# A change to a kernel

A Trainium2 kernel in raw Bass. Each change is traced through the code before it is run; then its result is given, and at the end why.

## The inputs

From the reference program:

~~~python
D_MODEL = 1024
BATCH = 1
SEQ = 256
DEPTH = 2
DEC_BATCH = 8
DEC_SEQ = 1
PAST_LEN = 2048
PAGE_SIZE = 128
N_EVEN = (DEPTH + 1) // 2
N_ODD = DEPTH // 2
MIX_WIDTH = D_MODEL
HG_HEADS = 4
HG_DK = 128
HG_DV = MIX_WIDTH // 2 // HG_HEADS
GLA_HEADS = 4
GLA_DV = MIX_WIDTH // 2 // GLA_HEADS
GLA_DK = GLA_DV // 2
GLA_RANK = 16
GLA_GATE_NORM = 16.0
ML_HEADS = 4
ML_DV = MIX_WIDTH // ML_HEADS
ML_DK = ML_DV // 2
CONV_W = 4
ML_QK = 2 * ML_HEADS * ML_DK
D_FF_DENSE = 2816
D_FF_EXPERT = 3584
N_EXPERTS = 8
TOP_K = 2
CHUNK = 64
EPS = 1e-5
ALPHA = (2.0 * DEPTH) ** 0.25
BETA = (8.0 * DEPTH) ** -0.25
EVEN_WIDTHS = (HG_HEADS * HG_DK, HG_HEADS * HG_DK, HG_HEADS * HG_DV, HG_HEADS * HG_DV,
               GLA_HEADS * GLA_DK, GLA_HEADS * GLA_DK, GLA_HEADS * GLA_DV, GLA_HEADS * GLA_DV,
               GLA_RANK)
EVEN_IN = (2 * HG_HEADS * HG_DK + 2 * HG_HEADS * HG_DV + 2 * GLA_HEADS * GLA_DK
           + 2 * GLA_HEADS * GLA_DV + GLA_RANK)
F32 = jnp.float32
~~~

The reference program's inputs, by name, type and shape:

~~~text
x_prompt: float32 [1, 256, 1024]
x_sample: float32 [8, 1, 1024]
state_hgrn: float32 [1, 8, 4, 128, 128]
state_gla: float32 [1, 8, 4, 64, 128]
state_mlstm_C: float32 [1, 8, 4, 128, 256]
state_mlstm_n: float32 [1, 8, 4, 128]
state_mlstm_m: float32 [1, 8, 4]
state_mlstm_conv: float32 [1, 8, 3, 1024]
w_in_even: float32 [1, 1024, 3600]
hg_lower_bounds: float32 [2, 512]
w_gk: float32 [1, 16, 256]
b_gk: float32 [1, 256]
gn_hg: float32 [1, 128]
gn_gla: float32 [1, 128]
w_out_even: float32 [1, 1024, 1024]
w1_dense: float32 [1, 1024, 2816]
w3_dense: float32 [1, 1024, 2816]
w2_dense: float32 [1, 2816, 1024]
w_in_odd: float32 [1, 1024, 3080]
b_gate_odd: float32 [1, 8]
conv_w: float32 [1, 4, 1024]
conv_b: float32 [1, 1024]
hn_w: float32 [1, 1024]
w_out_odd: float32 [1, 1024, 1024]
w_router: float32 [1, 1024, 8]
w1_moe: float32 [1, 8, 1024, 3584]
w3_moe: float32 [1, 8, 1024, 3584]
w2_moe: float32 [1, 8, 3584, 1024]
ln1_g: float32 [2, 1024]
ln1_b: float32 [2, 1024]
ln2_g: float32 [2, 1024]
ln2_b: float32 [2, 1024]
~~~

## The kernel

This version passes the check below. Parts that the changes do not touch are left out, as marked.

~~~python
import concourse.bass as bass
from concourse import mybir
from contextlib import ExitStack
import numpy as np
F32 = mybir.dt.float32
F32R = mybir.dt.float32r
I32 = mybir.dt.int32
U32 = mybir.dt.uint32
ALU = mybir.AluOpType
ACT = mybir.ActivationFunctionType
AX = mybir.AxisListType
P = 128
D = 1024
KD = D // P
NP_ = 256
NS = 8
# ... lines 17 to 30 left out
MH = 4
MDV = 256
ML_SCALE = 128 ** -0.5
GLA_SCALE = GLA_DK ** -0.5
NE = 8
FE = 3584 // P
CAP = P
MAXPASS = -(-N // CAP)
TT = [(0, P), (P, P), (2 * P, NS)]
RING = 4
BLK = 512
NBLK = FE * P // BLK
GPJ = 3 * FE
NSPLIT = 4
W13_AT, W2_AT, ORDER = [], [], []
for _b in range(NBLK + 1):
    if _b < NBLK:
        W13_AT.append(len(ORDER))
        ORDER += [(_w, _b, _k) for _k in range(KD // 2) for _w in ("w1", "w3")]
    if _b > 0:
        W2_AT.append(len(ORDER))
        ORDER += [("w2", _b - 1, _f) for _f in range(BLK // P)]
# ... lines 53 to 65 stand in the diff
SBUF_TOP, SBUF_LOW = 229344, 4224
ARENA_AT = SBUF_TOP - 4 * ARENA
SLOT = 3072
IN0 = [*range(0, 4), *range(20, 24), *range(4, 8), 16, 17, *range(24, 28), 18, 19, *range(12, 16), *range(8, 12)]
HF, GK, HI, GV, HQ, GQ, HGATE, GGATE = (0, 16, 20, 24, 4, 18, 8, 12)
OUT0_ORDER = [4, 5, 6, 7, 0, 1, 2, 3]
IN1_LOADS = [(0, 4), (8, 9), (1, 5), (2, 3), (10, 11), (6,), (12, 13), (7,), (14, 15), (16, 17), (18, 19), (20, 21), (22, 23)]
IN1 = [i for l in IN1_LOADS for i in l]
QK1 = [i for i in IN1 if i < 2 * MH]
V1, OG1 = 8, 16
PAIRS = NS // 2
HAHEAD = 3
TOKENS_AT = 14848
# ... lines 79 to 96 left out
def decoder_step(nc, A):
    ctx = ExitStack()
    with ctx:
# ... lines 100 to 107 left out
        def sem(name):
            return ctx.enter_context(nc.semaphore(name))
# ... lines 110 to 126 left out
        state = in_arena("state", [P, STATE], F32, ARENA - STATE)
        arena = in_arena("arena", [P, ARENA], F32, 0)
# ... lines 129 to 141 left out
        cur = [0]
        def region(cols, rows=P):
            a = cur[0]
            cur[0] += cols
            assert cur[0] <= ARENA - STATE, cur[0]
            return arena[0:rows, a:a + cols]
# ... lines 148 to 158 left out
        S = region(KT * P).rearrange("p (j n) -> p j n", j=KT)
# ... lines 160 to 171 left out
        v0 = state[:, 6144:6144 + HV * N].rearrange("p (j n) -> p j n", j=HV)
        S0 = state[:, 0:6144].rearrange("p (j b n) -> p j b n", j=KT, b=NS)
        vrow = gate0[0:NS].rearrange("p j n -> p (j n)")[:, 0:D]
        vb = arena[:, VB_AT:VB_AT + NS * KT * P].rearrange("p (b j n) -> p b j n", b=NS, j=KT)
# ... lines 176 to 188 left out
        cur[0] = 0
        hT = region(FD * N).rearrange("p (f n) -> p f n", f=FD)
        sil = region(2 * N).rearrange("p (a n) -> p a n", a=2)
        cur[0] = 0
        us = region(KD * 4 * NS).rearrange("p (j r b) -> p j r b", j=KD, r=4)
        tail = region(KD * 3).rearrange("p (j t) -> p j t", j=KD)
        ucsg = region(5 * N)
        uc = ucsg[:, 0:3 * N].rearrange("p (a n) -> p a n", a=3)
        sg = ucsg[:, 3 * N:5 * N].rearrange("p (a n) -> p a n", a=2)
        vrow1 = ucsg[0:NS, 0:D]
        qkf = region(KD * N)
        qk = qkf.rearrange("p (j n) -> p j n", j=KD)
        ogf = region(KD * N)
        og = ogf.rearrange("p (j n) -> p j n", j=KD)
        vtokf = region(2 * D)
        vtok = vtokf.rearrange("p (a n) -> p a n", a=2)
        Dkf = region(2 * 384)
        Dk = Dkf.rearrange("p (a n) -> p a n", a=2)
# ... lines 207 to 214 stand in the diff
        Cout = region(2 * 257).rearrange("p (a n) -> p a n", a=2)
        acol = region(2 * MH).rearrange("p (s h) -> p s h", s=2)
        fwb = region(MH * 3 * NS).rearrange("p (h w b) -> p h w b", h=MH, w=3)
        n0 = region(MH * NS).rearrange("p (h b) -> p h b", h=MH)
        ki = region(MH * NS).rearrange("p (h b) -> p h b", h=MH)
        qns = region(2 * MH * NS).rearrange("p (i h b) -> p i h b", i=2, h=MH)
        kv = region(MH * 2 * NS).rearrange("p (h v b) -> p h v b", h=MH, v=2)
        qs = region(MH * NS).rearrange("p (h b) -> p h b", h=MH)
        dens = region(MH * NS).rearrange("p (h b) -> p h b", h=MH)
        hssq = region(KD * NS).rearrange("p (j b) -> p j b", j=KD)
        stds = region(MH * NS).rearrange("p (h b) -> p h b", h=MH)
        rows = region(5 * N, MH).rearrange("p (i n) -> p i n", i=5)
# ... lines 227 to 229 left out
        assert cur[0] <= TOKENS_AT, cur[0]
        v1 = SQ
        hsq = v1
        Cs = state[:, 0:8192].rearrange("p (h b n) -> p h b n", h=MH, b=NS)
        h1 = R
        cur[0] = 0
# ... lines 236 to 258 left out
        yh = in_arena("yh", [P, D], F32R, -(-cur[0] // 8) * 8)
        yl = in_arena("yl", [P, D], F32R, -(-cur[0] // 8) * 8 + D)
        yrow = in_arena("yrow", [P, D], F32, -(-cur[0] // 8) * 8 + 2 * D + N)
        GT = in_arena("GT", [P, N], F32R, -(-cur[0] // 8) * 8 + 2 * D)
# ... lines 263 to 273 left out
        xh_ready, xl_ready = sem("xh_ready"), sem("xl_ready")
# ... lines 275 to 277 left out
        psum_ready = sem("psum_ready")
# ... lines 279 to 303 left out
        vrow1_ready, vrow1_stored, vb1_loaded = sem("vrow1_ready"), sem("vrow1_stored"), [sem(f"vb1_loaded{b}") for b in range(NS)]
        qn_ready, kv_ready, cnew_ready = sem("qn_ready"), sem("kv_ready"), sem("cnew_ready")
        cout_ready, hs_ready, hcs_ready, hssq_ready, stds_ready = (sem("cout_ready"), sem("hs_ready"), sem("hcs_ready"),
                                                                   sem("hssq_ready"), sem("stds_ready"))
        hc_ready, hsq_ready, hstd_ready, y1_ready = sem("hc_ready"), sem("hsq_ready"), sem("hstd_ready"), sem("y1_ready")
        xtok_ready, route1, route2, sel_ready, more_ready = (sem("xtok_ready"), sem("route1"), sem("route2"),
                                                             sem("sel_ready"), sem("more_ready"))
        racc_ready = sem("racc_ready")
        token_ready, slot_psum, slot_ready = sem("token_ready"), sem("slot_psum"), sem("slot_ready")
        row_ready, rows_stored, zero_stored, row_clear, row_loaded = (sem("row_ready"), sem("rows_stored"), sem("zero_stored"),
                                                                      sem("row_clear"), sem("row_loaded"))
        sum_at_ready, y_added = sem("sum_at_ready"), sem("y_added")
        g_ready, xg_psum, gathered, xgh_ready, xgl_ready = (sem("g_ready"), sem("xg_psum"), sem("gathered"),
                                                            sem("xgh_ready"), sem("xgl_ready"))
        granule_used, whi_ready, wlo_ready = sem("granule_used"), sem("whi_ready"), sem("wlo_ready")
        silE_ready, hb_ready, t_psum, hTh_ready, hT_ready = (sem("silE_ready"), sem("hb_ready"), sem("t_psum"),
                                                             sem("hTh_ready"), sem("hT_ready"))
# ... lines 321 to 327 stand in the diff
        for s in range(0, 28, 2):
            assert IN0[s + 1] == IN0[s] + 1
            loads.append(("w_in0", IN0[s], 2))
        for i in range(0, 8, 3):
            loads.append(("w_out0", i, min(3, 8 - i)))
        loads += [("w13", i, 1) for i in range(FD)]
        for i in range(0, FD, 3):
            loads.append(("w2", i, min(3, FD - i)))
        for l in IN1_LOADS:
            loads.append(("w_in1", l[0], len(l)))
        for i in range(0, 8, 3):
            loads.append(("w_out1", i, min(3, 8 - i)))
        LS = {(n, i): s for s, (n, i, _) in enumerate(loads)}
# ... lines 341 to 355 left out
        behind1 = {3: ["gg"], 5: [("vt1", 0)], 7: ["acol", "fw", ("bc", 0), ("bc", 1)], 8: [("kt1", 0), ("sc1", 0)],
                   9: [("kt1", 1), ("sc1", 1), ("ns", 0), ("vt1", 1)], 10: [("en", 0), ("num", 0), ("den", 0)], 11: [("C", 0), ("ns", 1)],
                   12: [("en", 1), ("num", 1), ("den", 1)], 13: [("hm", 0), ("bc", 2), ("tns", 0)],
                   14: [("kt1", 2), ("sc1", 2), ("C", 1)], 15: [("vt1", 2), ("ns", 2), ("hv", 0)],
                   16: [("en", 2), ("num", 2), ("den", 2)], 17: [("bc", 3), ("kt1", 3), ("sc1", 3), ("hm", 1)],
                   18: [("vt1", 3), ("tns", 1), ("ns", 3), ("C", 2)], 19: [("en", 3), ("num", 3), ("den", 3)],
                   20: [("vs1", 0), ("vs1", 1), ("hv", 1), "qn", ("tns", 2)], 21: [("C", 3), ("hm", 2), ("tns", 3)],
# ... lines 363 to 367 left out
        J = {n: i for i, n in enumerate(jobs)}
        NJOB = len(jobs)
        assert len(J) == NJOB
# ... lines 371 to 385 left out
        def shift_bank(n):
            return bank[J[("mix", n, 1)] % 8]
# ... lines 388 to 392 left out
        def wait_tile_used(eng, g):
            name = tiles[g][2]
            if name[0] != "w2":
                eng.wait_ge(psum_ready, J[name] + 1)
            elif name[1] < FD - 2:
                eng.wait_ge(w2_used, name[1] + 1)
            else:
                eng.wait_ge(psum_ready, J[("mix", 1, KD - 1)] + 1)
        def wait_h_free(eng, f):
            if f < KD:
                eng.wait_ge(psum_ready, J[("h3", FD - 1)] + 1)
            else:
                eng.wait_ge(w2_used, f - KD + 1)
        def see(eng, name):
            eng.wait_ge(psum_ready, J[name] + 1)
            return bank[J[name] % 8]
        def freed(name):
            return bank_free[J[name] % 8]
        def wait_taken(eng, name):
            eng.wait_ge(bank_free[J[name] % 8], J[name] // 8 + 1)
# ... lines 413 to 430 left out
        def _(sp):
            for i in range(2):
                c = slice(KD // 2 * i, KD // 2 * (i + 1))
                sp.dma_start(X[:, c, :], A["x"][:, c, :]).then_inc(x_loaded[i], 16)
            def load(s):
# ... lines 436 to 438 left out
                width = A[name].shape[2]
                step = MH if name == "w_in1" and i < MH and n == 2 and i != 2 else 1
                sp.dma_start(ring[:, s % RING, 0:n * width].rearrange("p (t f) -> p t f", t=n),
                             A[name][i:i + step * (n - 1) + 1:step].rearrange("t p f -> p t f")).then_inc(slot_loaded[s % RING], 16)
            sp.dma_start(ring[:, 0, 0:D], A["w_in0"][IN0[0]]).then_inc(first_tile_loaded, 16)
            sp.dma_start(ring[:, 0, D:2 * D], A["w_in0"][IN0[1]]).then_inc(slot_loaded[0], 16)
            load(1)
            sp.dma_start(con[:], A["con"]).then_inc(small_loaded, 16)
            sp.dma_start(vec[:], A["vec"]).then_inc(small_loaded, 16)
            sp.dma_start(wgr[:], A["w_gr"]).then_inc(small_loaded, 16)
            sp.dma_start(wgk[:], A["w_gk"]).then_inc(small_loaded, 16)
            sp.dma_start(wgate[:], A["w_gate"]).then_inc(small_loaded, 16)
            sp.dma_start(wrout[:], A["w_router"]).then_inc(small_loaded, 16)
            sp.dma_start(bgate[:], A["b_gate"]).then_inc(small_loaded, 16)
            sp.dma_start(m0[:], A["m0"]).then_inc(small_loaded, 16)
            for s in range(2, NL):
                load(s)
            def expert(job, row0, first=False):
                for f in range(FE):
                    if first and f < RING:
                        wait_slot_used(sp, NL + f - RING)
                    else:
                        sp.wait_ge(wlo_ready, job * GPJ + 3 * (f - RING + 1))
                    sp.dma_start(ring[:, (NL + f) % RING, :],
                                 A["w_moe"][bass.ds(row0 + f, 1)].rearrange("t p f -> p (t f)"))\
                      .then_inc(slot_loaded[(NL + f) % RING], 16)
            expert(0, 0, first=True)
            with sp.Fori(1, NE) as e:
                expert(e, e * FE)
            sp.wait_ge(more_ready, 1)
            more = sp.value_load(nmore[0:1, 0:1], min_val=0, max_val=MAXPASS - 1)
            with sp.If(more > 0):
                with sp.Fori(1, more + 1) as p:
                    with sp.Fori(0, NE) as e:
                        expert(p * NE + e, e * FE)
        @block.tensor
        def _(pe):
# ... lines 476 to 483 left out
            def done(ins):
                ins.then_inc(psum_ready, 1)
# ... lines 486 to 493 left out
            def projection(first, last, stage):
                for g in range(first, last):
                    out = job(tiles[g][2])[:, 0:N]
                    pe.wait_ge(low_ready, g + 1)
                    for n, c in enumerate(OUT0_ORDER if stage == 1 else range(KD)):
                        if g == first:
                            pe.wait_ge(xl_ready, KD * stage + n + 1)
# ... lines 501 to 511 left out
            def projection_by_inputs(first, last, stage):
                outs = [job(tiles[g][2])[:, 0:N] for g in range(first, last)]
                pe.wait_ge(low_ready, last)
# ... lines 515 to 521 left out
                for c in range(KD):
                    w = slice(c * P, (c + 1) * P)
                    pe.wait_ge(xh_ready, KD * stage + c + 1)
                    for g, out in zip(range(first, last), outs):
                        pe.matmul(out, whi[:, g % NSPLIT, w], hi[:, c, :], start=(c == 0), stop=False)
                        pe.matmul(out, wlo[:, g % NSPLIT, w], hi[:, c, :], start=False, stop=False)
                    pe.wait_ge(xl_ready, KD * stage + c + 1)
                    for g, out in zip(range(first, last), outs):
# ... lines 530 to 536 left out
            for c in range(KD):
                pe.wait_ge(xl_ready, c + 1)
# ... lines 539 to 561 left out
            def turned_values(m):
                last = (HI if m < 2 else GV) + 2 * (m % 2) + 1
                wait_taken(pe, ("z", last))
# ... lines 565 to 735 left out
            def centred_sum(n, k):
                pe.wait_ge(r_ready, KD * n + k + 1)
                return pe.matmul(bank[J[("mean", n)] % 8][:, 0:N], ones, R[:, k, :], start=(n == 1 and k == 2),
                                 stop=(k == KD - 1))
            def square_sum_of(n, k, start=False, stop=False):
                pe.wait_ge(sq_ready, squares_at(n, k))
                return pe.matmul(bank[J[("var", n)] % 8][:, 0:N], ones, SQ[:, k, :], start=start, stop=stop)
# ... lines 743 to 748 left out
            def out_projection(first, stage, n):
                if n == 2:
                    pe.wait_ge(low_ready, first + 1)
                    out = bank[J[("mix", 2, 0)] % 8][:, 0:N]
                    pe.wait_ge(bank_free[J[("mix", 2, 0)] % 8], J[("mix", 2, 0)] // 8)
# ... lines 754 to 765 left out
                for i, c in enumerate(OUT0_ORDER if stage == 1 else range(KD)):
# ... lines 767 to 769 left out
                    if i == 5:
                        pe.wait_ge(dsum_ready, n // 2 + 1)
                        pe.matmul(bank[J[("mean", n)] % 8][:, 0:N], ones, SQ[:, 7, :], start=True, stop=False)
                done(mm)
                pe.wait_ge(sqsum_ready, n + 1)
                pe.matmul(bank[J[("var", n)] % 8][:, 0:N], ones, SQ[:, 0, :], start=True, stop=False)
                done(centred_sum(n, 7))
                done(square_sum_of(n, 7, stop=True))
            def layernorm():
# ... lines 779 to 781 left out
                mm.then_inc(psum_ready, 1)
# ... lines 783 to 785 left out
                mm.then_inc(psum_ready, 1)
# ... lines 787 to 824 left out
            for k in range(2):
                mm = pe.matmul(bank[J[("var", 1)] % 8][:, 0:N], ones, SQ[:, k, :], start=False, stop=(k == 1))
# ... lines 827 to 867 left out
            def weighted_values(h):
# ... lines 869 to 873 left out
                for v in range(2):
                    c0 = h * MDV + v * P
# ... lines 876 to 882 left out
            def final_state(h):
                pe.wait_ge(kw_ready, h + 1)
                out = job(("C", h))
                for s in range(2):
                    pe.matmul(out[:, 0:MDV], kw[:, h % 2, s, :], vtok[:, s, h * MDV:(h + 1) * MDV],
                              start=(s == 0), stop=(s == 1))
                for s in range(2):
                    mm = pe.matmul(out[:, MDV:MDV + 1], kw[:, h % 2, s, :], one, start=(s == 0), stop=(s == 1))
                done(mm)
            def state_products(p):
                out = job(("ns", p))
                for h in range(MH):
                    mm = pe.matmul(out[32 * h:32 * h + 32, :], qk[:, h, N - 32:N], Cs[:, h, 2 * p:2 * p + 2, :], start=True, stop=True)
                done(mm)
            def turned_state_products(p):
                wait_taken(pe, ("ns", p))
                turned_products(("tns", p), nsb[:, p % 2, :])
# ... lines 900 to 1045 left out
            def hidden(j, b, first=0, last=KD // 2):
                g0_ = W13_AT[b]
                for kp in range(first, last):
# ... lines 1049 to 1064 left out
            def down(j, b, first=0, end=8):
# ... lines 1066 to 1069 left out
                last = b == NBLK - 1
                for step in range(first, end):
# ... lines 1072 to 1074 left out
                    mm = split_product(bank[4 + a], hTh[:, b % 2, f, :], hTl[:, b % 2, f, :], wh[:, c], wl[:, c],
                                       b == 0 and f == 0, last and f == 3)
                    if a == 1:
                        mm.then_inc(granule_used, 1)
                    elif last and f == 3:
# ... lines 1080 to 1092 left out
            def turned_sum(j, k):
                if k == 0:
                    pe.wait_ge(y_added, j * 16 + 48)
                else:
                    pe.wait_ge(sc_added, k)
# ... lines 1098 to 1103 left out
            def expert(j, last=False):
                hidden(j, 0, 1)
                for b in range(1, NBLK):
                    if W13_AT[b] > SELECT_AT + NSPLIT >= W13_AT[b - 1] and not last:
                        pick(j + 1)
                    hidden(j, b)
                    if last and b in SUM_AT:
                        turned_sum(j, 2 * SUM_AT.index(b))
                    if b < NBLK - 1:
                        down(j, b - 1)
                    if last and b in SUM_AT:
                        turned_sum(j, 2 * SUM_AT.index(b) + 1)
                down(j, NBLK - 2, 0, 4)
                turn(j, NBLK - 1)
                down(j, NBLK - 2, 4, 8)
                if not last:
                    gather(j + 1)
                down(j, NBLK - 1)
                if not last:
                    begin(j + 1)
                else:
                    scatter(j)
            spare_bank = J[("xt", 0, 0)] % 8
# ... lines 1127 to 1137 left out
            more = pe.value_load(nmore[0:1, 0:1], min_val=0, max_val=MAXPASS - 1)
            with pe.Fori(0, more * NE + (NE - 1)) as j:
                expert(j)
            expert(more * NE + (NE - 1), last=True)
            layernorm()
        @block.scalar
        def _(act):
# ... lines 1145 to 1165 left out
            act.dma_start(maskf, A["scan_mask"]).then_inc(scan_mask_loaded, 16)
# ... lines 1167 to 1177 left out
            act.dma_start(state[:, 0:6144], A["state0"]).then_inc(state0_loaded, 16)
# ... lines 1179 to 1312 left out
            def deviation(n):
                see(act, ("mean", n))
                act.wait_ge(sqsum_ready, n + 1)
                A_(SQ[:, 2, :], bank[J[("mean", n)] % 8][:, 0:N], ACT.Square, scale=1.0 / D).then_inc(meansq_ready, 1)
# ... lines 1317 to 1372 left out
            act.dma_start(us[:, :, 0:3, :].rearrange("p j r b -> p j (r b)"), A["conv0"]).then_inc(conv_loaded, 16)
            act.dma_start(n0, A["n0"]).then_inc(conv_loaded, 16)
            act.dma_start(state[:, 0:8192], A["state1"]).then_inc(state1_loaded, 16)
# ... lines 1376 to 1426 left out
            def take_state_products(p):
                if p >= 2:
                    act.wait_ge(psum_ready, J[("tns", p - 2)] + 1)
# ... lines 1430 to 1433 left out
            def head_scale(h):
                own.settle(take(("hv", h), hsq[:, 2 * h, 0:NP_], ACT.Ln, n=NP_, scale=1.0 / MDV, bias=eps))
                act.nop().then_inc(freed(("hv", h)), 1)
                A_(hsq[:, 2 * h, 0:NP_], hsq[:, 2 * h, 0:NP_], ACT.Exp, scale=-0.5).then_inc(hstd_ready, 1)
            def scaled_states(b):
                for h in range(MH):
                    own.start(A_(Cs[:, h, b, :], Cs[:, h, b, :], ACT.Copy, scale=fwb[:, h, 1, b:b + 1]))
                own.wait()
                act.nop().then_inc(kv_ready, 1)
# ... lines 1443 to 1542 left out
            own.settle(take("hvs", stds.rearrange("p h b -> p (h b)"), ACT.Ln, n=MH * NS, scale=1.0 / MDV, bias=eps))
# ... lines 1544 to 1548 left out
            act.wait_ge(psum_ready, J[("y", IN1[23])] + 1)
# ... lines 1550 to 1562 left out
            for b in range(NSPLIT + 1, NS):
                scaled_states(b)
                square(2, b - 1)
            square(2, 7)
            layernorm(2)
            def round_granule(j, g, first=False):
                s = NL + g // 3
                if g % 3 == 0:
                    act.wait_ge(slot_loaded[s % RING], 16 * (s // RING + 1) + j * (16 * FE // RING))
                if not first:
                    act.wait_ge(granule_used, j * GPJ + (g + 1))
                A_(whi[:, g % NSPLIT, :], ring[:, s % RING, (g % 3) * D:(g % 3 + 1) * D], ACT.Copy).then_inc(whi_ready, 1)
            take("lgT", logitsT, ACT.Copy, rows=NE).then_inc(lgT_ready, 1)
# ... lines 1576 to 1582 stand in the diff
                act.wait_ge(xtok_ready, 2 * t + 2)
                for a in range(2):
                    act.nop().then_inc(freed(("xt", t, a)), 1)
                act.dma_start(xrows[t0:t0 + n], xtok[0:n, t, :]).then_inc(rows_stored, 16)
                if t == 1:
                    act.wait_ge(route1, 1)
                    A_(w12[:, 0, :], w12[:, 0, :], ACT.Exp).then_inc(route2, 1)
            nc.scalar.preload_act_table_set("silu_and_others")
            for g in range(NSPLIT):
                round_granule(0, g, first=True)
            def take_gathered(j):
                for a in range(2):
                    act.wait_ge(xg_psum, j * 2 + (a + 1))
                    A_(xgh[:, 4 * a:4 * a + 4, :].rearrange("p k n -> p (k n)"), bank[GATHER_BANK[a]], ACT.Copy)\
                        .then_inc(xgh_ready, 1)
            def expert(j, last=False):
                nc.scalar.preload_act_table_set("silu_and_others")
                for g in range(AHEAD, GPJ):
                    round_granule(j, g)
                    if g in SILU_AT:
                        b = SILU_AT[g]
                        act.wait_ge(granule_used, j * GPJ + (W13_AT[b] + 8 + NSPLIT))
                        A_(sE, bank[2 * (b % 2)], ACT.Silu).then_inc(silE_ready, 1)
                    if g in TURNED_AT:
                        b = TURNED_AT[g]
                        act.wait_ge(t_psum, j * NBLK + (b + 1))
                        A_(hTh[:, b % 2].rearrange("p f n -> p (f n)"), bank[TURN_BANK], ACT.Copy).then_inc(hTh_ready, 1)
                if not last:
                    take_gathered(j + 1)
                    for g in range(GPJ, GPJ + NSPLIT - 1):
                        round_granule(j, g)
# ... lines 1614 to 1619 stand in the diff
                A_(y[:, BLK:D], bank[5], ACT.Copy).then_inc(yh_ready, 1)
                if not last:
                    for g in range(GPJ + NSPLIT - 1, GPJ + AHEAD):
                        round_granule(j, g)
            act.nop().then_inc(yh_ready, 1)
            take_gathered(0)
            for g in range(NSPLIT, AHEAD):
                round_granule(0, g)
            act.wait_ge(more_ready, 1)
            more = act.value_load(nmore[0:1, 0:1], min_val=0, max_val=MAXPASS - 1)
            with act.Fori(0, more * NE + (NE - 1)) as j:
                expert(j)
            expert(more * NE + (NE - 1), last=True)
# ... lines 1633 to 1637 left out
            act.wait_ge(psum_ready, NJOB + 2)
# ... lines 1639 to 1644 left out
        def _(dve):
            own = Own(dve, dve_own)
            V = nc.vector
            def rest_of_input(src, k, stage):
                dve.wait_ge(xh_ready, KD * stage + (OUT0_ORDER.index(k) if stage == 1 else k) + 1)
                hi, lo = Xin[stage]
                V.tensor_tensor(lo[:, k, :], src[:, k, :], hi[:, k, :].bitcast(F32), ALU.subtract).then_inc(xl_ready, 1)
            def rest_of_tiles(first, last):
                for g in range(first, last):
# ... lines 1654 to 1881 left out
            def rest_of_x(n, k):
                dve.wait_ge(xh_ready, KD * (n + 2) + k + 1)
                dve.wait_ge(x_ready, KD * n + k + 1)
                V.tensor_tensor(Xl[:, k, :], X[:, k, :], Xh[:, k, :].bitcast(F32), ALU.subtract).then_inc(xl_ready, 1)
            def layernorm(n, g=None):
                see(dve, ("var", n))
                dve.wait_ge(meansq_ready, n + 1)
                V.scalar_tensor_tensor(out=nm[:], in0=bank[J[("var", n)] % 8][:, 0:N], scalar=1.0 / D, in1=SQ[:, 2, :],
# ... lines 1890 to 1922 left out
            def out_tile(n, k, g=None, state=None):
                if k < 2:
                    residual(n, k)
                else:
                    if k % 2 == 0:
                        base(n, k)
                    centred_residual(n, k)
                    if k == 3:
                        centred_first(n)
                if g is not None:
                    rest_of_tiles(g, g + 1)
                if state is not None:
                    new_sample_state(*state)
                if k == 5:
                    sum_to_fifth(n)
                if k == 6:
                    sum_to_sixth(n)
                    first_squares(n)
                    own.settle(more_squares(n))
                    last_squares(n)
            for k in range(KD - 1):
                out_tile(0, k, g=TOUT0 + NSPLIT + k)
            out_tile(0, 7)
# ... lines 1946 to 2016 left out
            def weights(h):
                a = h % 2
                dve.wait_ge(decay_ready, h + 1)
                if h >= 2:
                    dve.wait_ge(psum_ready, J[("C", h - 2)] + 1)
# ... lines 2022 to 2039 left out
            def centre(h):
                hh = h1[:, 2 * h:2 * h + 2, 0:NP_]
                own.settle(V.scalar_tensor_tensor(out=hh, in0=bc(see(dve, ("hm", h))[:, 0:NP_].unsqueeze(1), [P, 2, NP_]),
                                                  scalar=-1.0 / MDV, in1=hh, op0=ALU.mult, op1=ALU.add))
# ... lines 2044 to 2064 left out
            def take_state_products(p):
                diag = bass.AP(see(dve, ("tns", p)).tensor, N % 32 + 16 + 2 * p, [[512, P], [32, MH], [P, 2], [2 * P + 1, 2]])
                own.settle(V.tensor_scalar(hs[:, :, :, 2 * p:2 * p + 2], diag, ML_SCALE, None, ALU.mult))
                dve.nop().then_inc(freed(("tns", p)), 1)
            def sample_sums():
                own.settle(V.tensor_scalar(qs, qk[:, 0:MH, NP_:N], ML_SCALE, None, ALU.mult))
                own.start(V.tensor_tensor(ki, qk[:, MH:2 * MH, NP_:N], fwb[:, :, 0, :], ALU.mult))
                own.settle(V.tensor_tensor(n0, n0, fwb[:, :, 1, :], ALU.mult))
                own.settle(V.tensor_tensor(n0, n0, ki, ALU.add))
                own.start(V.tensor_tensor(qns[:, 0], n0, qs, ALU.mult))
                own.start(V.tensor_tensor(qns[:, 1], ki, qs, ALU.mult))
# ... lines 2076 to 2092 left out
            def centre_samples():
                mean = see(dve, "hms")[:, 0:MH * NS].rearrange("p (h b) -> p h b", h=MH)
                for v in range(2):
                    own.start(V.scalar_tensor_tensor(out=hs[:, :, v, :], in0=mean, scalar=-1.0 / MDV, in1=hs[:, :, v, :],
# ... lines 2097 to 2105 left out
            def new_sample_state(b, first, n):
                dve.wait_ge(vb1_loaded[b], 16)
                dve.wait_ge(kv_ready, b + 1)
                for h in range(first, first + n):
                    own.start(V.scalar_tensor_tensor(out=Cs[:, h, b, :], in0=vb1[b][:, h * MDV:(h + 1) * MDV],
                                                     scalar=ki[:, h, b:b + 1], in1=Cs[:, h, b, :], op0=ALU.mult, op1=ALU.add))
                if first + n == MH:
                    own.wait()
                    dve.nop().then_inc(cnew_ready, 1)
# ... lines 2115 to 2212 left out
            normed1(2)
            normed_samples()
            gated1(2)
            for h in range(3):
                gated_samples1(h)
            for k in range(4):
                rest_of_input(og, k, 4)
            normed1(3)
            gated1(3)
            gated_samples1(3)
            for k in range(4, KD):
                rest_of_input(og, k, 4)
            tile(23)
            for k in range(NSPLIT):
                out_tile(2, k, g=TOUT1 + NSPLIT + k, state=(k // 2, 2 * (k % 2), 2))
            for k in range(NSPLIT, KD):
                out_tile(2, k)
            layernorm(2)
            dve.wait_ge(x_ready, KD * 3)
            def rest_of_granule(j, g):
                s = NL + g // 3
                dve.wait_ge(whi_ready, j * GPJ + (g + 1))
                V.tensor_tensor(wlo[:, g % NSPLIT, :], ring[:, s % RING, (g % 3) * D:(g % 3 + 1) * D],
# ... lines 2236 to 2242 stand in the diff
            own.wait()
            out = see(dve, "lg")
            own.start(V.tensor_copy(L[:, 0:2, :], out[:, 0:2 * NE].rearrange("p (t e) -> p t e", t=2)))
            own.start(V.tensor_copy(L[0:NS, 2, :], out[0:NS, 2 * NE:3 * NE]))
            own.wait()
            dve.nop().then_inc(freed("lg"), 1)
            for t in range(3):
                own.start(V.max(mx[:, t, :], L[:, t, :]))
            own.wait()
            for t in range(3):
                own.start(V.max_index(idx[:, t, :], mx[:, t, :], L[:, t, :]))
            V.tensor_tensor(w12[:, 0, :], mx[:, :, 1], mx[:, :, 0], ALU.subtract).then_inc(route1, 1)
# ... lines 2255 to 2294 left out
                dve.wait_ge(gathered, j * 3 + 3)
            def row_numbers(j, b=SLOT_BANK):
                dve.wait_ge(slot_psum, j + 1)
                V.tensor_copy(slotn, bank[b][:, 0:2]).then_inc(slot_ready, 1)
                V.tensor_scalar(row_at[:], bank[b][:, 0:1], float(N), None, ALU.add).then_inc(row_ready, 1)
            def slots(j):
                dve.wait_ge(slot_ready, j * 2 + 1)
                V.tensor_copy(slot, slotn).then_inc(slot_ready, 1)
                dve.wait_ge(slot_ready, j * 2 + 2)
            def sum_rows(j):
                V.scalar_tensor_tensor(out=free_row[:, 1:2], in0=slot[:, 0:1], scalar=0.0, in1=free_row[:, 0:1],
                                       op0=ALU.is_equal, op1=ALU.mult).then_inc(sum_at_ready, 1)
                dve.wait_ge(sum_at_ready, j * 2 + 1)
# ... lines 2308 to 2315 stand in the diff
                                    ALU.subtract).then_inc(xgl_ready, 1)
            dve.nop().then_inc(xgl_ready, 1)
            own.start(V.tensor_scalar(free_row[:, 0:1], token[:, 0:1], 0.0, None, ALU.add))
            own.settle(V.tensor_scalar(mcnt[:, 1:2], mcnt[:, 0:1], float(CAP), None, ALU.is_gt))
            own.settle(V.tensor_scalar(mcnt[:, 2:3], mcnt[:, 0:1], float(2 * CAP), None, ALU.is_gt))
            own.settle(V.tensor_tensor(mcnt[:, 3:4], mcnt[:, 1:2], mcnt[:, 2:3], ALU.add))
# ... lines 2322 to 2328 stand in the diff
                rest_of_granule(0, g)
            dve.wait_ge(more_ready, 1)
            more = dve.value_load(nmore[0:1, 0:1], min_val=0, max_val=MAXPASS - 1)
            def rest_of_y(j, a):
# ... lines 2333 to 2344 stand in the diff
                        V.scalar_tensor_tensor(out=hb, in0=sE, scalar=slot[:, 1:2], in1=bank[2 * (b % 2) + 1],
                                               op0=ALU.mult, op1=ALU.mult).then_inc(hb_ready, 1)
                    if g in TURNED_AT:
                        b = TURNED_AT[g]
                        dve.wait_ge(hTh_ready, j * NBLK + (b + 1))
                        V.tensor_tensor(hTl[:, b % 2].rearrange("p f n -> p (f n)"), bank[TURN_BANK],
                                        hTh[:, b % 2].bitcast(F32).rearrange("p f n -> p (f n)"),
                                        ALU.subtract).then_inc(hT_ready, 1)
                    if last and g in SUM_ADDED_AT:
                        k = SUM_ADDED_AT[g]
                        dve.wait_ge(sc_psum, k + 1)
                        V.tensor_tensor(R[:, k, :], R[:, k, :], bank[SUM_BANK][:, 0:N], ALU.add).then_inc(sc_added, 1)
                    if g == SELECT_AT and not last:
                        sum_rows(j)
                        selection(j + 1)
                        dve.nop().then_inc(g_ready, 1)
                    if g == PICK_AT and not last:
                        row_numbers(j + 1)
                if not last:
                    split_gathered(j + 1)
                    for g in range(GPJ, GPJ + NSPLIT - 1):
                        rest_of_granule(j, g)
                if not last:
                    for g in range(GPJ + NSPLIT - 1, GPJ + AHEAD):
                        rest_of_granule(j, g)
                    return
                rest_of_y(j, 0)
                rest_of_y(j, 1)
                dve.wait_ge(sc_added, KD)
# ... lines 2374 to 2380 stand in the diff
            dve.wait_ge(psum_ready, NJOB + 1)
            for i in range(KD // 2):
                pair = R[:, 2 * i:2 * i + 2, :]
                V.scalar_tensor_tensor(out=pair, in0=bc(bank[0][:, 0:N].unsqueeze(1), [P, 2, N]), scalar=-1.0 / D, in1=pair,
                                       op0=ALU.mult, op1=ALU.add).then_inc(centred, 1)
            dve.wait_ge(rstd_ready, 4)
            dve.wait_ge(centred, KD // 2)
            for k in range(KD):
                V.scalar_tensor_tensor(out=R[:, k, :], in0=R[:, k, :], scalar=vec_(LN_OF[3][0], k), in1=nm[:],
                                       op0=ALU.mult, op1=ALU.mult).then_inc(scaled, 1)
            dve.wait_ge(x_ready, KD * 4)
            dve.nop().then_inc(out_ready, 1)
        @block.gpsimd
        def _(pool):
            Pv = nc.gpsimd
            Pv.memset(whi[:, NSPLIT - 1, 0:P + N].bitcast(F32), 1.0).then_inc(part_ready, 1)
            pool.wait_ge(part_ready, 1)
            for j in range(GPAIR):
                Pv.memset(q0[GLA_DK:P, HG + 2 * j, :], 0.0).then_inc(q_zeroed, 1)
                Pv.memset(q0[0:GLA_DK, HG + 2 * j + 1, :], 0.0).then_inc(q_zeroed, 1)
            pool.wait_ge(q_zeroed, GL)
            Pv.memset(part[:], 1.0 / (2 * P)).then_inc(part_ready, 1)
            pool.wait_ge(part_ready, 2)
            Pv.iota(token[:, 0:1], [[0, 1]], base=0, channel_multiplier=1).then_inc(token_ready, 1)
# ... lines 2405 to 2411 left out
            pool.dma_start(A["o_state0p"], S).then_inc(stored0, 16)
            pool.wait_ge(vrow_stored, 16)
            pool.wait_ge(psum_ready, J[("mix", 0, KD - 1)] + 1)
# ... lines 2415 to 2422 left out
            pool.dma_start(A["o_state0s"], state[:, 0:6144]).then_inc(stored0, 16)
# ... lines 2424 to 2426 left out
            with nc.allow_non_contiguous_dma(reason="three columns of each row"):
                pool.dma_start(A["o_convp"], tail).then_inc(stored1, 16)
                pool.dma_start(A["o_convs"], us[:, :, 1:4, :].rearrange("p j r b -> p j (r b)")).then_inc(stored1, 16)
                pool.wait_ge(rows_ready, 1)
                pool.dma_start(A["o_m"], rows[:, 4, NP_ - 1:N]).then_inc(stored1, 16)
            for h in range(MH - 1):
                pool.wait_ge(cout_ready, h + 1)
                pool.dma_start(A["o_Cp"][:, h], Cout[:, h % 2, :]).then_inc(cp_stored[h], 16)
            pool.wait_ge(qn_ready, 1)
            pool.dma_start(A["o_ns"], n0).then_inc(stored1, 16)
            pool.wait_ge(vrow1_ready, 1)
            pool.dma_start(vrows, vrow1).then_inc(vrow1_stored, 16)
            pool.wait_ge(vrow1_stored, 16)
            for b in range(NS):
                if b == 2:
                    pool.wait_ge(psum_ready, J[("C", MH - 1)] + 1)
# ... lines 2443 to 2461 stand in the diff
            pool.wait_ge(zero_stored, 16)
            pool.wait_ge(rows_stored, 16 * 3)
            pool.wait_ge(more_ready, 1)
            more = pool.value_load(nmore[0:1, 0:1], min_val=0, max_val=MAXPASS - 1)
            with pool.Fori(1, more * NE + NE) as j:
                pool.wait_ge(row_ready, j + 1)
                pool.wait_ge(xg_psum, j * 2)
                pool.nop().then_inc(row_clear, 1)
                fetch_rows()
                pool.wait_ge(sum_at_ready, j * 2)
                pool.wait_ge(yh_ready, j * 2 + 1)
                pool.nop().then_inc(row_clear, 1)
                pool.indirect_dma_start(ysum, bass.IndirectOffsetOnAxis(ap=sum_at[:, 0:1], axis=0), yrow[:], None,
                                        compute_op=ALU.add).then_inc(y_added, 16)
# ... lines 2476 to 2486 stand in the diff
    "o_Cs": (P, MH * NS * MDV),
}
def _tiles(w):
    k, n = w.shape
    return w.reshape(k // P, P, n // P, P).transpose(2, 1, 0, 3).reshape(n // P, P, k)
def _columns(v):
    return v.reshape(-1, P).T
def _constants():
    p = np.arange(P)[:, None]
    f = np.arange(P)[None, :]
    parts = {
        "ident": (p == f), "ones": np.ones((P, P)), "causal64": (p % CH <= f[:, :CH]),
        "neg": np.where(p > f, -1e30, 0.0), "before": (p < f), "iota": np.broadcast_to(f, (P, P)),
# ... lines 2500 to 2550 left out
def kernel(**inputs):
# ... lines 2552 to 2555 left out
    A = {n: nc.dram_tensor(f"in_{n}", t.shape, mybir.dt.from_np(t.dtype), kind="ExternalInput").ap()
         for n, t in arrays.items()}
    for n, shape in _OUT.items():
        A[n] = nc.dram_tensor(n, shape, F32, kind="ExternalOutput").ap()
    decoder_step(nc, A)
# ... lines 2561 to 2569 left out
    C_p = o["o_Cp"][:, :, :MDV].transpose(1, 0, 2)[None, None]
    n_p = o["o_Cp"][:, :, MDV].T[None, None]
    m_p = o["o_m"][:, 0][None, None]
    conv_p = o["o_convp"].transpose(2, 1, 0).reshape(3, D)[None, None]
    C_s = o["o_Cs"].reshape(P, MH, NS, MDV).transpose(2, 1, 0, 3)[None]
# ... lines 2575 to 2579 left out
~~~

## The check

Each version is built for the chip and then run in the instruction-level simulator with its race detector on. The run must end, and the outputs must be finite and agree with the reference within bounds. A version can fail by a data race, a semaphore race, a deadlock, NaN or inf, wrong values, a read of memory that it has not written, or a refusal by the build. The simulator fills memory that was never written with NaN and refuses most reads of bytes that still belong to an earlier tile. The race detector takes semaphore waits and drains, with what follows from them, as order. Queue order serves between TensorE's matmuls and transposes, except in the row-tile case below; on another engine it does not order a compute instruction's write after an earlier compute instruction's read, whatever the distance. It also counts as data races, when nothing orders them, two engines on one PSUM bank and 32-partition quadrant, reads included; two matmuls from different row tiles of one tiling mode into one bank and quadrant; and two Pool instructions in which different Q7 cores both read or both write the same 16 partitions, the cores being counted from each operand's start partition. A wait on an engine's compute instruction covers its earlier compute instructions. Most reads of SBUF or PSUM bytes last written under another tensor's name are refused, padding included.

## Change 1, to the kernel above

~~~diff
--- before.py
+++ after.py
@@ -53,13 +53,13 @@
 assert len(ORDER) == GPJ
 SILU_AT = {W13_AT[_b] + (11 if _b < NBLK - 1 else 10): _b for _b in range(NBLK)}
 TURNED_AT = {(W13_AT[_b + 1] + 3 if _b < NBLK - 1 else W2_AT[_b - 1] + 1) + NSPLIT: _b for _b in range(NBLK)}
-POOL_STATES = 2
 TURN_BANK, SLOT_BANK, FIRST_SLOT_BANK = 6, 7, 5
 GATHER_BANK = [7, 2]
 SCATTER_BANK = [6, 7, 3, 2, 4, 5, 6, 7]
 SUM_BANK, SUM_AT = 7, [2, 3, 4, 5]
 SUM_ADDED_AT = {(W13_AT[_b + 1] if _i else W2_AT[_b - 1]) + NSPLIT - 1: 2 * _n + _i for _n, _b in enumerate(SUM_AT) for _i in range(2)}
 SELECT_AT, PICK_AT = 28, 56
+STATES_AT = {10: 4, 23: 5, 37: 6, 49: 7}
 AHEAD = 8
 ARENA = 23376
 STATE = 8256
@@ -207,8 +207,9 @@
         Pr = region(2 * 384).rearrange("p (a n) -> p a n", a=2)
         kw = region(2 * 256).rearrange("p (a s n) -> p a s n", a=2, s=2)
         DK_AT = cur[0] - 2 * (384 + 384 + 256)
+        ARG_AT = cur[0]
         vb1 = [qkf[:, 0:D], qkf[:, D:2 * D], vtokf[:, 0:D], vtokf[:, D:2 * D], arena[:, DK_AT:DK_AT + D],
-               arena[:, DK_AT + D:DK_AT + 2 * D], ogf[:, 0:D], ogf[:, D:2 * D]]
+               arena[:, DK_AT + D:DK_AT + 2 * D], arena[:, ARG_AT:ARG_AT + D], arena[:, ARG_AT + D:ARG_AT + 2 * D]]
         arg = region(2 * 256).rearrange("p (a n) -> p a n", a=2)
         t1 = region(2 * NP_).rearrange("p (a n) -> p a n", a=2)
         nsb = region(2 * 512).rearrange("p (a n) -> p a n", a=2)
@@ -321,7 +322,6 @@
         y_psum, yh_ready, yl_ready = sem("y_psum"), sem("yh_ready"), sem("yl_ready")
         lgT_ready, gt_ready, sc_psum, sc_added = sem("lgT_ready"), sem("gt_ready"), sem("sc_psum"), sem("sc_added")
         out_ready = sem("out_ready")
-        vk_ready = sem("vk_ready")
         stored0, stored1, stored = sem("stored0"), sem("stored1"), sem("stored")
         cp_stored = [sem(f"cp_stored{h}") for h in range(MH)]
         loads = []
@@ -1576,7 +1576,7 @@
             act.wait_ge(lgT_ready, 1)
             act.nop().then_inc(freed("lgT"), 1)
             wait_layer1_stored(act)
-            act.wait_ge(cnew_ready, NS)
+            act.wait_ge(cnew_ready, 2)
             for t, (t0, n) in enumerate(TT):
                 for a in range(2):
                     take(("xt", t, a), xtok[0:n, t, a * 512:(a + 1) * 512], ACT.Copy, n=512, rows=n).then_inc(xtok_ready, 1)
@@ -1614,6 +1614,7 @@
                 y = yh if last else yrow
                 act.wait_ge(y_psum, j + 1)
                 if not last:
+                    act.wait_ge(cnew_ready, NS)
                     act.wait_ge(y_added, j * 16 + 16)
                 A_(y[:, 0:BLK], bank[4], ACT.Copy).then_inc(yh_ready, 1)
                 act.wait_ge(granule_used, j * GPJ + (GPJ + NSPLIT))
@@ -2236,7 +2237,6 @@
                                 whi[:, g % NSPLIT, :].bitcast(F32), ALU.subtract).then_inc(wlo_ready, 1)
             wait_layer1_stored(dve)
             dve.wait_ge(token_ready, 4)
-            dve.wait_ge(cnew_ready, NS)
             own.start(V.memset(L, 0.0))
             for t, (t0, n) in enumerate(TT):
                 own.start(V.tensor_scalar(picked[:, t, 0:1], token[:, 0:1], float(t0 - N), None, ALU.add))
@@ -2308,8 +2308,11 @@
                 dve.wait_ge(y_added, j * 16 + 16)
                 V.scalar_tensor_tensor(out=sum_at[:], in0=free_row[:, 1:2], scalar=float(N), in1=slot[:, 0:1],
                                        op0=ALU.add, op1=ALU.add).then_inc(sum_at_ready, 1)
-            def split_gathered(j):
+            def split_gathered(j, between=()):
                 for a in range(2):
+                    if a == 1:
+                        for b in between:
+                            new_sample_state(b, 0, MH)
                     dve.wait_ge(xgh_ready, j * 2 + (a + 1))
                     V.tensor_tensor(xgl[:, 4 * a:4 * a + 4, :].rearrange("p k n -> p (k n)"), bank[GATHER_BANK[a]],
                                     xgh[:, 4 * a:4 * a + 4, :].bitcast(F32).rearrange("p k n -> p (k n)"),
@@ -2322,7 +2325,7 @@
             V.tensor_copy(nmore[:], mcnt[0:1, 3:4]).then_inc(more_ready, 1)
             for g in range(NSPLIT):
                 rest_of_granule(0, g)
-            split_gathered(0)
+            split_gathered(0, between=(2, 3))
             row_numbers(0, FIRST_SLOT_BANK)
             own.settle(V.tensor_scalar(R[:], X[:], ALPHA, None, ALU.mult))
             for g in range(NSPLIT, AHEAD):
@@ -2333,12 +2336,14 @@
                 dve.wait_ge(yh_ready, j * 2 + (a + 2))
                 cols = slice(a * BLK, (a + 1) * BLK)
                 V.tensor_tensor(yl[:, cols], bank[4 + a], yh[:, cols].bitcast(F32), ALU.subtract).then_inc(yl_ready, 1)
-            def expert(j, last=False):
+            def expert(j, last=False, states={}):
                 slots(j)
                 if last:
                     V.tensor_scalar(GT[:], tokens[:], slot[:, 0:1], None, ALU.is_equal).then_inc(gt_ready, 1)
                 for g in range(AHEAD, GPJ):
                     rest_of_granule(j, g)
+                    if g in states:
+                        new_sample_state(states[g], 0, MH)
                     if g in SILU_AT:
                         b = SILU_AT[g]
                         dve.wait_ge(silE_ready, j * NBLK + (b + 1))
@@ -2374,7 +2379,8 @@
                 for k in range(KD):
                     dve.wait_ge(sc_psum, KD + k + 1)
                     V.tensor_tensor(R[:, k, :], R[:, k, :], bank[SCATTER_BANK[k]][:, 0:N], ALU.add).then_inc(r_ready, 1)
-            with dve.Fori(0, more * NE + (NE - 1)) as j:
+            expert(0, states=STATES_AT)
+            with dve.Fori(1, more * NE + (NE - 1)) as j:
                 expert(j)
             expert(more * NE + (NE - 1), last=True)
             dve.wait_ge(r_ready, 4 * KD)
@@ -2443,19 +2449,7 @@
                 if b == 6:
                     pool.wait_ge(cout_ready, MH)
                     pool.dma_start(A["o_Cp"][:, MH - 1], Cout[:, (MH - 1) % 2, :]).then_inc(cp_stored[MH - 1], 16)
-                    pool.wait_ge(xl_ready, 5 * KD)
                 pool.dma_start(vb1[b], bc(vrows[b:b + 1], [P, D])).then_inc(vb1_loaded[b], 16)
-            for b in range(POOL_STATES, NS):
-                pool.wait_ge(vb1_loaded[b], 16)
-                pool.wait_ge(kv_ready, b + 1)
-                for h in range(MH):
-                    v = vb1[b][:, h * MDV:(h + 1) * MDV]
-                    Pv.tensor_scalar(v, v, ki[:, h, b:b + 1], None, ALU.mult).then_inc(vk_ready, 1)
-                pool.wait_ge(vk_ready, MH * (b - POOL_STATES + 1))
-                Pv.tensor_tensor(Cs[:, :, b, :], Cs[:, :, b, :], vb1[b].rearrange("p (h v) -> p h v", h=MH), ALU.add)\
-                    .then_inc(cnew_ready, 1)
-            pool.wait_ge(cnew_ready, NS)
-            pool.dma_start(A["o_Cs"], state[:, 0:8192]).then_inc(stored, 16)
             def fetch_rows():
                 pool.indirect_dma_start(xrow, None, xrows, bass.IndirectOffsetOnAxis(ap=row_at[:, 0:1], axis=0))\
                     .then_inc(row_loaded, 16)
@@ -2476,11 +2470,15 @@
                 pool.wait_ge(y_added, j * 16 + 16)
             pool.dma_start(xtok[:, 0:2, :], ysum[0:2 * P].rearrange("(t p) n -> p t n", t=2)).then_inc(y_added, 16)
             pool.dma_start(xtok[0:NS, 2, :], ysum[2 * P:N]).then_inc(y_added, 16)
+            pool.wait_ge(cnew_ready, NS)
+            for b in range(NS):
+                pool.wait_ge(sc_added, b + 1)
+                pool.dma_start(A["o_Cs"].rearrange("p (h b v) -> p h b v", h=MH, b=NS)[:, :, b, :], Cs[:, :, b, :]).then_inc(stored, 16)
             pool.wait_ge(out_ready, 1)
             pool.dma_start(A["o_y"], X[:]).then_inc(stored, 16)
             pool.wait_ge(stored0, 32)
             wait_layer1_stored(pool)
-            pool.wait_ge(stored, 16 * 2)
+            pool.wait_ge(stored, 16 * (NS + 1))
 _OUT = {
     "o_y": (P, KD, N), "o_state0p": (P, KT, P), "o_state0s": (P, KT * NS * P), "o_convp": (P, KD, 3),
     "o_convs": (P, KD, 3 * NS), "o_m": (MH, 1 + NS), "o_Cp": (P, MH, MDV + 1), "o_ns": (P, MH, NS),
~~~

### Trace

1. The hunks in order:
- Constants: `POOL_STATES` goes, `STATES_AT = {10: 4, 23: 5, 37: 6, 49: 7}` comes.
- `vb1[6]`, `vb1[7]` move from `ogf` to `arena` at `ARG_AT`.
- `vk_ready` goes.
- ScalarE before `xtok`: `cnew_ready` wait falls from 8 to 2.
- ScalarE before `yrow`: new `cnew_ready` wait of `NS`.
- VectorE before `L`: `cnew_ready` wait removed.
- `split_gathered` gains `between`; the call for expert 0 does states 2 and 3.
- VectorE `expert` gains `states`; expert 0 is unrolled and the loop starts at 1.
- Pool: `xl_ready` wait, products, sums and the early `o_Cs` store go.
- Pool tail: eight `o_Cs` stores, paced by `sc_added`; final count `16 * (NS + 1)`.

2. Addresses in columns: `us` 0-256, `tail` to 280, `ucsg` to 1600, `qkf` to 3712, `ogf` to 5824, `vtokf` to 7872, `Dkf` to 8640, `Pr` to 9408, `kw` (512) to 9920. `DK_AT` = 9920 - 2048 = 7872, so `vb1[4]` and `vb1[5]` fill 7872-9920. `ARG_AT` = 9920, so `vb1[6]` is 9920-10944 (`arg`, `t1`) and `vb1[7]` is 10944-11968 (exactly `nsb`). `Cout` starts at 11968 and is not touched. All are views of the tensor `arena`, so no foreign name is read, and the total does not grow.

3. Are `arg`, `t1` and `nsb` dead when the loads start? Pool waits at b=2 for `psum_ready` of `("C", 3)` and at b=6 for `cout_ready` at 4. The list `behind1[21]` is `("C", 3), ("hm", 2), ("tns", 3)`, so the PE finishes C 3 before tns 3, which reads `nsb[:, 1, :]` at 11456-11968. The b=2 wait alone does not cover that read. `cout_ready` is incremented in lines left out. If the engine that makes the fourth `Cout` has already consumed tns 3, its increment covers the PE read, since VectorE's `take_state_products(3)` waits on that job through `see`. The same increment would cover the last use of `t1`. The deciding order is not printed, so this stays a possible fault, not a shown one. The removed `xl_ready` wait belonged to `ogf`, which the split of layer 1 reads; no load goes there any more.

4. Count of `cnew_ready`: `out_tile(2, k, state=(k // 2, 2 * (k % 2), 2))` for k = 0..3 covers b = 0 and 1, giving 2. `split_gathered(0, between=(2, 3))` gives 4. Expert 0 at g = 10, 23, 37, 49 gives 5, 6, 7, 8. All keys lie in the range from `AHEAD` = 8 to `GPJ` = 84. VectorE is now the only incrementer, so waits of 2 and 8 each have one meaning.

5. Operands of the new updates: `scalar_tensor_tensor` on VectorE, all SBUF, `ki` as a [P,1] scalar, start partition 0 throughout, the same form as b = 0, 1. Each call waits for `vb1_loaded[b]` at 16 and `kv_ready` at b+1. ScalarE issues `scaled_states` up to b = 7 before `layernorm(2)`, and its `nop` follows `own.wait()`. The four heads write disjoint columns, and `own.wait()` stands before the increment. `Own` counts in Python; expert 0 is outside the loop, so the counts remain static.

6. Could this deadlock? ScalarE in expert 0 waits for 8 before `yrow`. VectorE reaches g = 49 needing `whi_ready` 50, and ScalarE rounds granules up to 86 before that wait. PE progress to granule 49 needs no y copy. The vb1 loads on Pool precede its expert loop and need only layer 1 jobs. No cycle appears.

7. Do MoE buffers overwrite live rows or `ki` (12618-12650)? `xtok` is written after a count of 2, so it may lie over `qkf` only. `yrow` is guarded by 8. Pool's `fetch_rows` in trip j = 1 waits for `row_ready` 2; `row_numbers(1)` runs at g = `PICK_AT` = 56, after state 7 at g = 49, so that fetch follows every use of vb1. `hTh` first needs `hb` from VectorE, issued after states 2 and 3. The placements in lines 236-258, and the source of the zero store, are left out. `yh`, `yl` and `GT` are written in the last expert, at least seven experts later, behind VectorE's progress.

8. May Cs live until the tail? In the old code the `o_Cs` store was awaited only by the final `stored` wait, while the MoE phase ran on. Any printed or hidden MoE write into that range that nothing ordered after that store would already have raced with the DMA, and no wait on `stored` is printed before the end. Cs at 15120-23312 is therefore likely free of later writers.

9. Loops: with more = 0, VectorE runs expert 0, then 1..6, then 7 last; ScalarE runs 0..6, then 7. With more = 1 the unrolled expert is still 0 and the last is 15. Every semaphore formula uses j with the same values. Removing the wait before `L` drops ordering against Pool's elementwise work, which no longer exists.

10. Tail: Pool waits for `cnew_ready` 8, then `sc_added` 1..8. `SUM_ADDED_AT` holds eight entries (four blocks, two each), so `sc_added` reaches 8, as VectorE's own `KD` wait needs. The store view `p (h b v)` matches `Cs[:, :, b, :]`: [128, 4, 256] on both sides, with 1 KiB contiguous runs. The Trainium skill says a DMA has landed only at its full increment of 16; eight state stores plus `o_y` give 9 × 16 = 144, equal to `16 * (NS + 1)`. They write disjoint DRAM.

11. Weighing: no certain fault is found. The riskiest new access is the load of `vb1[7]` over `nsb`, closed, if at all, by `pool.wait_ge(cout_ready, MH)`; next come the unprinted MoE placements against vb1[2..7] and `ki`. If the load is early, a data race is met first. The fit of g = 49 before `PICK_AT` = 56, and of the guard before `yrow`, points to consistent ordering. The forecast is a pass with moderate doubt.

Verdict before the run: it passes the check (chance of passing: 68 in 100).

### Result

The version failed with a data race.

~~~text
RaceCondition: Single-core race (core 0)
WRITE(arena_50) without proper synchronization with prior op READ(arena_50) which is PE instruction #3386, but this WRITE is only synchronized with PE instructions through #3383. The current op is SDMA packets on SWDGE queue 0 (qPoolDynamic) engines 0,1,2,3,4,5,6,7,8,9,10,11,12,13,14,15 (#26 on engine 0).
Prior Instruction I-5057 :  PE Matmult wait:S[bank_free4]>=26 out=[dt.float32@bank4_set:[[512, 128], [1, 128]]] in=[dt.float32@con_set:[[707, 128], [1, 128]], dt.float32@arena_50_set+11456:[[23376, 128], [1, 128]]] start_tensor_calc=True stop_tensor_calc=True is_transpose=True tile_size=(128, 128) tile_position=(0, 0) 
Current Instruction I-12424 :  PL DMACopy out=[dt.float32@arena_50_set+10944:[[23376, 128], [1, 1024]]] in=[dt.float32@vrows_set+7168:[[0, 128], [1, 1024]]] queue=qPoolDynamic mode=Copy oob_is_err=True cce_op=AluOpType.bypass single_packet=False ant_dge_precooked=False  update:S[vb1_loaded7]+=16
  Fil
~~~

## Trying a fix

Step 3 found it: PE #3386, a transpose of `nsb[:, 1, :]` at 11456 for `("tns", 3)`, is unordered against the `vb1[7]` load at 10944; Pool has PE only through #3383. Restoring the removed `xl_ready` wait likely orders both loads after all layer-1 scratch uses.

~~~diff
--- before.py
+++ after.py
@@ -2450,4 +2450,5 @@
                     pool.wait_ge(cout_ready, MH)
                     pool.dma_start(A["o_Cp"][:, MH - 1], Cout[:, (MH - 1) % 2, :]).then_inc(cp_stored[MH - 1], 16)
+                    pool.wait_ge(xl_ready, 5 * KD)
                 pool.dma_start(vb1[b], bc(vrows[b:b + 1], [P, D])).then_inc(vb1_loaded[b], 16)
             def fetch_rows():
~~~

The count of 40 follows VectorE's `gated_samples1(3)`, which likely needs the products taken from `("tns", 3)`, so the PE read is covered, and likely `arg` and `t1` too. States 0 and 1 use earlier loads, so no cycle arises. The unprinted MoE placements against `vb1[4]` to `vb1[7]` and `ki` remain the chief risk, since a hidden second race could show there. Chance of passing: 77 in 100.

The patched version gave wrong values.

~~~text
output 0 (1, 256, 1024): relative error 1.992e-05 (under 2e-2 is asked for); farthest at (0, 102, 653): 4.4117889404296875 for 4.411316394805908
output 1 (8, 1, 1024): relative error 1.022e-05 (under 2e-2 is asked for); farthest at (7, 0, 77): -9.205534934997559 for -9.20568561553955
output 2 (1, 1, 4, 128, 128): relative error 6.129e-06 (under 2e-2 is asked for); farthest at (0, 0, 2, 21, 76): -1.4817742109298706 for -1.4817975759506226
output 3 (1, 1, 4, 64, 128): relative error 5.831e-06 (under 2e-2 is asked for); farthest at (0, 0, 0, 4, 43): -19.595491409301758 for -19.59565544128418
output 4 (1, 1, 4, 128, 256): relative error 2.590e-05 (under 2e-2 is asked for); farthest at (0, 0, 3, 29, 210): -70.29932403564453 for -70.30297088623047
output 5 (1, 1, 4, 128): relative error 2.352e-05 (under 2e-2 is asked for); farthest at (0, 0, 2, 56): 10.978145599365234 for 10.977714538574219
[cut]
~~~

### A second try, on top of the first

The first fault is gone: no race is reported. Another it hid now shows. Outputs 0 to 5 agree; the cut message does not show which output is wrong. The sample state `o_Cs` is likely. `vb1[2]` to `vb1[5]` fill 5824-9920 and load before the `o_Cp` store of head 3. `wait_layer1_stored` likely waits for that store, whose increment follows those loads' writes. MoE scratch can then overwrite the rows without a race. The change left state 5 until g = 23, after `hb` is written at g = 11, and let `xtok` and `L` be written after two states. The repair consumes rows 2 to 5 before that scratch. States 6 and 7, whose rows load later, stay in expert 0.

~~~diff
--- before.py
+++ after.py
@@ -60,5 +60,5 @@
 SUM_ADDED_AT = {(W13_AT[_b + 1] if _i else W2_AT[_b - 1]) + NSPLIT - 1: 2 * _n + _i for _n, _b in enumerate(SUM_AT) for _i in range(2)}
 SELECT_AT, PICK_AT = 28, 56
-STATES_AT = {10: 4, 23: 5, 37: 6, 49: 7}
+STATES_AT = {37: 6, 49: 7}
 AHEAD = 8
 ARENA = 23376
@@ -1577,5 +1577,5 @@
             act.nop().then_inc(freed("lgT"), 1)
             wait_layer1_stored(act)
-            act.wait_ge(cnew_ready, 2)
+            act.wait_ge(cnew_ready, 6)
             for t, (t0, n) in enumerate(TT):
                 for a in range(2):
@@ -2238,4 +2238,6 @@
             wait_layer1_stored(dve)
             dve.wait_ge(token_ready, 4)
+            for b in range(2, 6):
+                new_sample_state(b, 0, MH)
             own.start(V.memset(L, 0.0))
             for t, (t0, n) in enumerate(TT):
@@ -2326,5 +2328,5 @@
             for g in range(NSPLIT):
                 rest_of_granule(0, g)
-            split_gathered(0, between=(2, 3))
+            split_gathered(0)
             row_numbers(0, FIRST_SLOT_BANK)
             own.settle(V.tensor_scalar(R[:], X[:], ALPHA, None, ALU.mult))
~~~

States 2 to 5 now finish before VectorE writes `L` and ScalarE writes `xtok`, so scratch over 5824-9920 comes later. `cnew_ready` goes 2, 6, 7, 8; the final count is unchanged. ScalarE scales all states beforehand, so no cycle appears. The doubt lies in unprinted placements: scratch over `ki` would leave the values wrong. Chance of passing: 57 in 100.

The patched version passed the check.

The runs confirm the race gone and all outputs within bounds; the patched version was not run on a chip. It cures the race with more order than the reported read needs: the `xl_ready` wait of 40 holds two loads where `("tns", 3)` suffices for that read. States 2 to 5 lose their overlap with the MoE phase; whether all four had to move is not shown. Try two guessed the overwriting tiles, and its account of `wait_layer1_stored` rests on lines left out. `between` stays unused.

## Why change 1 failed

The deciding rule is the check's: a write needs semaphore waits or drains, with what follows from them, to order it after another engine's earlier read, and a wait on a job earlier in the list does not cover a later one. Before the change `vb1[7]` lay in `ogf`, so `nsb` was no load target, and the load stood behind `pool.wait_ge(xl_ready, 5 * KD)`. On a chip, the Trainium skill states that engines are synchronised only through semaphores and that unsynced access to one memory is a real hazard. An early load would give the transposes V data, though whether the timing permits it there is not run.

The first try showed a second fault. A deferred reader needs each later writer of its operands to be ordered after it; an order that puts the writer first is no race, yet the values are wrong. The old `cnew_ready` waits for `NS`, before `L` and before `xtok`, guarded this. Moving states 2 to 5 back ahead of both cured it. The cut message shows no wrong output, so that rows were overwritten is inferred from the run that passed. Which tile overwrote what, and which of the four states it hit, rests on unprinted lines.

The trace in hindsight. Step 3 rightly left open whether `cout_ready` is incremented after tns 3 has been consumed. Step 11 went wrong: it forecast a pass on that open order, with the load "closed, if at all, by" that wait. The printed code gave no ground for it: `Cout`, with 257 columns per head, matches the output of `("C", h)`, which stands before `("tns", 3)` in the list, and no printed line ties `cout_ready` to `tns`. An access without a shown wait should have ranked as the likely failure.

Step 7 left the MoE placements open, and the second fault likely lay there. It named `hTh` as safe after states 2 and 3, which says nothing of states 4 and 5, and inferred from the count of 2 where `xtok` "may lie". Step 9 took the wait before `L` as order against Pool's products alone, though it also kept VectorE's own scratch writes after the state updates. Step 8's view that `Cs` may live until the tail fits the passing run of the patched version, which keeps the late stores.

To carry over. When a load target moves onto a buffer that another engine reads, find that buffer's last reader in the job order and require a wait that covers it: on that job, on a later one of the same engine, or on an increment that is ordered after it. A wait on a job earlier in the list, or on a product of it, does not by itself cover the reader. When a reader is deferred, check each write that its old wait held back: a write ordered before the reader spoils its values without any race.
